# A change to a kernel

A Trainium2 kernel in Tile. Each change is traced through the code before it is run; then its result is given, and at the end why.

## The inputs

From the reference program:

~~~python
D_MODEL = 1024
BATCH = 1
SEQ = 512
DEPTH = 1
MEM_LEN = 256
CONV_W = D_MODEL
CONV_K = 3
SB_HEADS = 8
SB_HEAD_DIM = 128
SB_W = SB_HEADS * SB_HEAD_DIM
Q_BLOCK = 128
X_HEADS = 4
X_HEAD_DIM = D_MODEL // X_HEADS
D_FF = 2816
RMS_EPS = 1e-6
PROJ_SIZES = (CONV_W, CONV_W, CONV_W, SB_W, SB_W, SB_W, D_MODEL, D_MODEL)
kernel_name = 'hybrid_conv_stickbreak_macaron_layer'
_drawn_inputs = setup_inputs
def setup_inputs(seed: int = 0) -> dict:
    key = jax.random.key(seed)
    ks = jax.random.split(key, 21)
    f32 = jnp.float32
    def dense(k, shape):
        return jax.random.normal(k, shape, f32) * (shape[0] ** -0.5)
    def gain(k):
        return 1.0 + 0.01 * jax.random.normal(k, (D_MODEL,), f32)
    return {
        'x': jax.random.normal(ks[0], (BATCH, SEQ, D_MODEL), f32),
        'mem': jax.random.normal(ks[1], (BATCH, MEM_LEN, D_MODEL), f32),
        'g_ffn1': gain(ks[2]),
        'w_ffn1_gu': dense(ks[3], (D_MODEL, 2 * D_FF)),
        'w_ffn1_down': dense(ks[4], (D_FF, D_MODEL)),
        'g_mix': gain(ks[5]),
        'w_in': dense(ks[6], (D_MODEL, sum(PROJ_SIZES))),
        'b_gate': 0.01 * jax.random.normal(ks[7], (2 * D_MODEL,), f32),
        'conv_w': jax.random.normal(ks[8], (CONV_K, CONV_W), f32) * (CONV_K ** -0.5),
        'w_conv_out': dense(ks[9], (CONV_W, D_MODEL)),
        'w_attn_out': dense(ks[10], (SB_W, D_MODEL)),
        'w_o': dense(ks[11], (D_MODEL, D_MODEL)),
        'g_cross': gain(ks[12]),
        'g_mem': gain(ks[13]),
        'w_cq': dense(ks[14], (D_MODEL, D_MODEL)),
        'w_ckv': dense(ks[15], (D_MODEL, 2 * D_MODEL)),
        'w_co': dense(ks[16], (D_MODEL, D_MODEL)),
        'g_ffn2': gain(ks[17]),
        'w_ffn2_gu': dense(ks[18], (D_MODEL, 2 * D_FF)),
        'w_ffn2_down': dense(ks[19], (D_FF, D_MODEL)),
        'g_final': gain(ks[20]),
    }
def setup_inputs(seed=0):
    import zlib
    import numpy as np
    out = dict(_drawn_inputs(seed))
    spreads = {}
    factors = {'g_ffn1': 8.0,
     'g_mix': 6.147,
     'b_gate': 33.378,
     'g_cross': 64.0,
     'g_mem': 64.0,
     'g_ffn2': 64.0,
     'g_final': 34.837}
    for name, (base, spread) in spreads.items():
        noise = np.random.default_rng([zlib.crc32(name.encode()), seed]).standard_normal(out[name].shape)
        drawn = base * np.exp(spread * noise) if base else spread * noise
        out[name] = __import__('jax').numpy.asarray(drawn.astype(out[name].dtype))
    for name, factor in factors.items():
        out[name] = (out[name] * factor).astype(out[name].dtype)
    return out
~~~

## The kernel

This version passes the check below. Parts that the changes do not touch are left out, as marked.

~~~python
from contextlib import ExitStack, contextmanager
import concourse.bass as bass
import concourse.tile as tile
from concourse import mybir
from concourse._compat import with_exitstack
from concourse.masks import make_identity
F32 = mybir.dt.float32
F32R = mybir.dt.float32r
I32 = mybir.dt.int32
AF = mybir.ActivationFunctionType
ALU = mybir.AluOpType
AX = mybir.AxisListType
P = 128
S = 512
D = 1024
KC = D // P
M = 256
FF = 2816
FC = FF // P
HEADS = 8
XH = 4
EPS = 1e-6
G_FFN1, G_MIX, G_CROSS, G_MEM, G_FFN2 = (8 * i for i in range(5))
B_GC, B_GS = 40, 48
CW = 56
NCONST = 80
BLOCKS = tuple((n, min(512, FF - n)) for n in range(0, FF, 512))
def _pairs():
    out = []
    for n, w in BLOCKS:
        c, m = n // P, w // P // 2
        out += [(c + j, c + m + j) for j in range(m)]
    return out
PAIRS = _pairs()
UP = (1, 2, 5, 3, 6, 7, 4)
DOWN = (1, 5, 6, 3, 7, 2, 4)
BANK = {1: "A", 2: "B", 3: "C", 4: "A", 5: "C", 6: "A", 7: "A"}
OPENS = (1, 2, 5)
SIDE = (1, 2, 4, 7, 6, 5, 3)
WIDE = 1408
AHEAD = 2
UNITS_AHEAD, LOADS_AHEAD = 4, 5
@with_exitstack
def layer_kernel(ctx, tc, xt, xr, memt, consts, g_final, w_gu1, w_dn1, w_dt1, w_qk, w_v, w_cx, w_cb, w_gate,
                 w_mix, w_o, w_ck, w_cv, w_cq, w_co, w_gu2, w_dn2, w_dt2, out):
    nc = tc.nc
    cpool = ctx.enter_context(tc.tile_pool(name="cpool", bufs=1))
    spool = ctx.enter_context(tc.tile_pool(name="spool", bufs=4))
    psum = ctx.enter_context(tc.tile_pool(name="psum", bufs=8, space=bass.MemoryType.PSUM))
    dram = ctx.enter_context(tc.tile_pool(name="dram", bufs=1, space=bass.MemoryType.DRAM))
    kept = ctx.enter_context(tc.tile_pool(name="kept", bufs=1))
    KEPT = dict(x1=((P, 1024), 4), whi=((P, 1024), 3), wlo=((P, 1024), 3), E=((P, 4, S), 2), A=((P, S), 8),
                first=((P, 1024), 2))
    pools = {}
    def kept_tile(tag, dt=F32):
        shape, n = KEPT[tag]
        return kept.tile(list(shape), dt, tag=tag, name=nm(tag), bufs=n)
    @contextmanager
    def phase(**bufs):
        with ExitStack() as s:
            for name, n in bufs.items():
                pools[name] = s.enter_context(tc.tile_pool(name=nm(name), bufs=n, reuse_waits="tile"))
            yield
    names = {}
    def nm(base):
        names[base] = names.get(base, 0) + 1
        return f"{base}{names[base]}"
    def act_tile(dt=F32):
        return pools["a"].tile([P, S], dt, tag="a", name=nm("a"))
    def front():
        out = [(kept_tile("A", F32R), kept_tile("A", F32R)) for _ in range(4)]
        for _ in range(2):
            t = kept_tile("E", F32R)
            out += [(t[:, 0, :], t[:, 1, :]), (t[:, 2, :], t[:, 3, :])]
        return out
    def wide_tile(dt=F32):
        return pools["a"].tile([P, WIDE], dt, tag="Z", name=nm("w"), bufs=3)
    def bank(shape=(P, S)):
        return psum.tile(list(shape), F32, tag="ps", name=nm("ps"))
    def zbank():
        return psum.tile([P, S], F32, tag="ps", name=nm("z"))
    cst = cpool.tile([P, NCONST], F32, name="cst")
    def col(base, i):
        return cst[:, base + i:base + i + 1]
    ident = cpool.tile([P, P], F32, name="ident")
    ones = cpool.tile([P, P], F32, name="ones")
    nc.gpsimd.memset(ones, 1.0)
    scratch = spool.tile([P, 1], F32, tag="scratch", name="scratch", bufs=1)
    nc.scalar.activation(scratch, ones[:, :1], AF.Copy)
    warm = zbank()
    for _ in range(8):
# ... lines 92 to 94 left out
    def dma(out_, in_, queue="sync", **kw):
        engine = getattr(nc, queue)
        if queue in last:
            with tc.issue_after(last[queue].ins):
                last[queue] = engine.dma_start(out=out_, in_=in_, **kw)
        else:
            last[queue] = engine.dma_start(out=out_, in_=in_, **kw)
    def mul(out_, a, b):
        nc.vector.tensor_tensor(out=out_, in0=a, in1=b, op=ALU.mult)
    def split_hi(hi, src, scale=None):
        if scale is None:
            nc.scalar.activation(hi, src, AF.Copy)
        else:
            nc.scalar.activation(hi, src, AF.Copy, scale=scale)
    def split_lo(lo, src, hi, scale=None):
        if scale is None:
            nc.vector.tensor_tensor(out=lo, in0=src, in1=hi.bitcast(F32), op=ALU.subtract)
        else:
            nc.vector.scalar_tensor_tensor(out=lo, in0=src, scalar=scale, in1=hi.bitcast(F32),
                                           op0=ALU.mult, op1=ALU.subtract)
    def split(src, scale=None, room=None):
        hi, lo = room or (act_tile(F32R), act_tile(F32R))
        split_hi(hi, src, scale)
        split_lo(lo, src, hi, scale)
        return hi, lo
    def split_narrow(src, scale=None):
        t = act_tile(F32R)
        hi, lo = t[:, :M], t[:, M:]
        split_hi(hi, src, scale)
        split_lo(lo, src, hi, scale)
        return hi, lo
    def split_some(src, c):
        hi = act_tile(F32R)
        lo = act_tile(F32R)
        split_hi(hi[:, c], src[:, c])
        split_lo(lo[:, c], src[:, c], hi[:, c])
        return hi, lo
    def mm3(ps, wh, wl, xh, xl, first, last, **kw):
        nc.tensor.matmul(ps, wh, xh, start=first, stop=False, **kw)
        nc.tensor.matmul(ps, wh, xl, start=False, stop=False, **kw)
        nc.tensor.matmul(ps, wl, xh, start=False, stop=last, **kw)
    prog = []
    def step(fn, block=None, half=0, width=P):
        prog.append((fn, block, half, width))
    def run():
# ... lines 140 to 145 left out
        def load():
            block = blocks[len(raws)]
            raws.append([])
            for half in range(2):
                raw = kept_tile("x1")
                dma(raw, block[:, half * 1024:(half + 1) * 1024])
                raws[-1].append(raw)
        def prepare(n):
            _, block, half, width = prog[n]
            at = next(i for i, b in enumerate(blocks) if b is block)
            while len(raws) < min(at + 2, len(blocks)):
                load()
            hi, lo = kept_tile("whi", F32R), kept_tile("wlo", F32R)
            src = raws[at][half]
            split_hi(hi, src)
            split_lo(lo, src, hi)
            parts[n] = tuple(t.rearrange("p (k c) -> p k c", c=width) for t in (hi, lo))
        ready = used = 0
        for n, (fn, block, _, _) in enumerate(prog):
# ... lines 165 to 174 left out
    held = []
    def evacuate(fn):
        if held:
            held.append(fn)
        else:
            fn()
    def hold():
        held.append(None)
    def release():
        fns = held[1:]
        held.clear()
        for fn in fns:
            fn()
    def tile_step(block, half, xs, evac, n=S, k0=0, ktot=KC, box=None):
        box = {} if box is None else box
        def fn(hi, lo):
            nk = hi.shape[1]
            if k0 == 0:
                box["ps"] = bank((P, n))
            ps = box["ps"]
            for k in range(nk):
                mm3(ps, hi[:, k, :], lo[:, k, :], *xs[k0 + k], k0 + k == 0, k0 + k == ktot - 1)
            if k0 + nk == ktot:
                evacuate(lambda: evac(ps))
        step(fn, block, half)
    def rows_steps(blocks, xs, ntok, evac):
        ps = {}
        for q in range(4):
            def fn(hi, lo, q=q):
                for t in range(ntok):
                    if q == 0:
                        ps[t] = bank()
                    c = slice(t * P, (t + 1) * P)
                    for k in range(2):
                        kk = 2 * q + k
                        xh, xl = xs[kk]
                        nc.tensor.matmul(ps[t], xh[:, c], hi[:, k, :], start=kk == 0, stop=False)
                        nc.tensor.matmul(ps[t], xh[:, c], lo[:, k, :], start=False, stop=False)
                        nc.tensor.matmul(ps[t], xl[:, c], hi[:, k, :], start=False, stop=kk == KC - 1)
                    if q == 3:
                        evacuate(lambda t=t: evac(t, ps[t]))
            step(fn, blocks[q // 2], q % 2, 512)
    class Norm:
        def __init__(self, n=S, room=act_tile):
            self.n, self.acc, self.room = n, None, room
        def square(self, h):
            sq = self.room()[:, :self.n]
            nc.scalar.activation(sq, h, AF.Square)
            return sq
        def add(self, h):
            sq = self.square(h)
            if self.acc is None:
                self.acc = sq
            else:
                nc.vector.tensor_tensor(out=self.acc, in0=self.acc, in1=sq, op=ALU.add)
        def reduce(self, last=None):
            nt = self.n // P
            ps = zbank()
            parts = [self.acc] if last is None else [self.acc, last]
            for part in parts:
                for t in range(nt):
                    nc.tensor.matmul(ps[:, t:t + 1], part[:, t * P:(t + 1) * P], ones[:, 0:1],
                                     start=part is self.acc and t == 0, stop=part is parts[-1],
                                     skip_group_check=True)
            self.newton(ps[:, :nt])
        def newton(self, sums):
            nt = self.n // P
            v = spool.tile([P, nt], F32, tag="nv", name=nm("nv"))
            nc.vector.tensor_scalar(out=v, in0=sums, scalar1=1.0 / D, scalar2=EPS, op0=ALU.mult, op1=ALU.add)
            yi = spool.tile([P, nt], I32, tag="nyi", name=nm("nyi"))
            nc.vector.tensor_scalar(out=yi, in0=v.bitcast(I32), scalar1=1, scalar2=None,
                                    op0=ALU.logical_shift_right)
            y0 = spool.tile([P, nt], I32, tag="ny0", name=nm("ny0"))
            nc.vector.tensor_scalar(out=y0, in0=yi, scalar1=-1.0, scalar2=float(0x5F3759DF),
                                    op0=ALU.mult, op1=ALU.add)
            y = y0.bitcast(F32)
            for _ in range(3):
                a = spool.tile([P, nt], F32, tag="na", name=nm("na"))
                nc.vector.scalar_tensor_tensor(out=a, in0=y, scalar=-0.5, in1=y, op0=ALU.mult, op1=ALU.mult)
                b = spool.tile([P, nt], F32, tag="nb", name=nm("nb"))
                nc.vector.tensor_tensor(out=b, in0=a, in1=v, op=ALU.mult)
                y2 = spool.tile([P, nt], F32, tag="ny", name=nm("ny"), bufs=8)
                nc.vector.scalar_tensor_tensor(out=y2, in0=b, scalar=1.5, in1=y, op0=ALU.add, op1=ALU.mult)
                y = y2
            self.cols = y
        def diagonal(self):
            self.dg = act_tile(F32R), act_tile(F32R)
            for t in range(self.n // P):
                hi, lo = (d[:, t * P:(t + 1) * P] for d in self.dg)
                y = self.cols[:, t:t + 1]
                nc.vector.tensor_scalar(out=hi, in0=ident, scalar1=y, scalar2=None, op0=ALU.mult)
                nc.vector.scalar_tensor_tensor(out=lo, in0=ident, scalar=y, in1=hi.bitcast(F32),
                                               op0=ALU.mult, op1=ALU.subtract)
        def spread(self, copy=None):
            ps = zbank()[:, :self.n]
            for i, d in enumerate(self.dg):
                nc.tensor.matmul(ps, ones_r, d[:, :self.n], start=i == 0, stop=i == 1)
            self.row = act_tile()[:, :self.n]
            if copy is None:
                nc.vector.tensor_copy(out=self.row, in_=ps)
            else:
                copy(self.row, ps)
        def spread_and_release(self):
            self.diagonal()
            self.spread()
            release()
    class Unit:
        def __init__(self, fn, need=-1, ready=lambda: True):
            self.fn, self.need, self.parts, self.ready = fn, need, None, ready
    class Plan:
        def __init__(self):
            self.steps, self.units, self.loads, self.loaded = [], [], [], 0
            self.behind = ()
        def step(self, fn):
            self.steps.append((fn, None))
        def load(self, fn):
            self.loads.append(fn)
            return len(self.loads) - 1
        def unit(self, fn, need, **kw):
            self.units.append(Unit(fn, need, **kw))
            return self.units[-1]
        def start_loads(self, upto):
            while self.loaded < min(upto, len(self.loads)):
                self.loads[self.loaded]()
                self.loaded += 1
        def run(self):
            made = 0
            place = {id(u): n for n, u in enumerate(self.units)}
            for fn, last in self.steps:
                if last is not None:
                    while made < min(place[id(last)] + 1 + UNITS_AHEAD, len(self.units)):
                        x = self.units[made]
                        if not x.ready():
                            break
                        self.start_loads(x.need + 1 + (LOADS_AHEAD if x.need not in (0, 1, 2, 3) else 2))
                        x.parts = x.fn()
                        made += 1
                fn()
    class Weights:
        STARTS = {"x1": 0, "x2": 3, "x3": 2}
        def __init__(self, plan, tiles, n, chain, tags):
            self.plan, self.src, self.n, self.t, self.at, self.chain, self.tags = plan, tiles, n, {}, {}, chain, tags
            self.size = [q[0].shape[-1] for q in tiles]
        def load(self, x, u):
            def fn():
                t = weight_tile(self.tags[x] + ("b" if u >= 4 and x != "x2" else ""))[:, :self.size[u]]
                dma(t, self.src[u][self.STARTS[x]], "gpsimd" if place in self.plan.behind else "sync")
                self.t[x, u] = t
            place = self.at[x, u] = self.plan.load(fn)
        EARLY = {1: ("x1", 1), 2: ("x2", None), 5: ("x1", "x3", "x1"), 3: ("x3", 1), 6: ("x1", "x1", "x2"),
                 7: ("x3", None), 4: ("x2", None)}
        LATE = {**EARLY, 2: ("x2", "x2", "x1"), 6: ("x1", None), 4: ("x1", None)}
        DMA_ONLY = {**EARLY, 5: ("x1", 2), 6: ("x1", 3), 4: ("x1", None)}
        def unit(self, i, u):
            tiles = [x for x in self.chain[i] if isinstance(x, str)]
            return self.plan.unit(lambda: self.make(i, u), max(self.at[x, u] for x in tiles))
        def make(self, i, u):
            x, *then = self.chain[i]
            x = self.t[x, u]
            parity["n"] += 1
            hi, lo = (weight_tile(tag + ("" if parity["n"] % 5 < 3 else "b"), F32R) for tag in ("whi", "wlo"))
            m = self.size[u]
            split_hi(hi[:, :m], x)
            split_lo(lo[:, :m], x, hi[:, :m])
            if len(then) == 2:
                src, dst = (self.t[k, u] for k in then)
                nc.vector.tensor_tensor(out=dst, in0=dst, in1=src, op=ALU.add)
            elif then[0] is not None:
                dma(x, self.src[u][then[0]], "gpsimd", accum_op=ALU.add)
            return [(hi[:, j:j + self.n], lo[:, j:j + self.n]) for j in range(0, m, self.n)]
    def mm_strassen(ps, sides, units, first, last, **kw):
        parts = [x for u in units for x in u.parts]
        for k, ((ah, al), (bh, bl)) in enumerate(zip(sides, parts)):
            nc.tensor.matmul(ps, ah, bh, start=first and k == 0, stop=False, **kw)
            nc.tensor.matmul(ps, ah, bl, start=False, stop=False, **kw)
            nc.tensor.matmul(ps, al, bh, start=False, stop=last and k == len(parts) - 1, **kw)
    xbufs = dict(x1b=2, x2=3, x3=4, x3b=2, whib=2, wlob=2)
    parity = {"n": 0}
    def weight_tile(tag, dt=F32):
        if tag in KEPT:
            return kept_tile(tag, dt)
        return pools["w"].tile([P, 1024], dt, tag=tag, name=nm(tag), bufs=xbufs[tag])
    def side_tile(dt=F32R, tag="side"):
        return pools["s"].tile([P, 1024], dt, tag=tag, name=nm("s"), bufs={"side": 8, "raw": 4}[tag])
    def up(g, r, w_gu, begin, source, norm):
        plan, parts = Plan(), {}
        plan.behind = (4, 5, 6, 7)
        spilled = [dram.tile([P, 7, min(4, len(PAIRS) - a), 256], F32, name=nm("spilled"))
                   for a in range(0, len(PAIRS), 4)]
        def half(t):
            return t.rearrange("p (k c) -> p k c", c=256)
        box = {}
        def operands():
            x = [kept_tile("E") for _ in range(2)]
            box["s3"], box["s4"] = x[0][:, :, 256:], x[1][:, :, :256]
            for k in range(2):
                src = source[:, 4 * k:4 * k + 4, :] if source is not None else x[k]
                box["a11" if k == 0 else "a12"], box["a21" if k == 0 else "a22"] = src[:, :, :256], src[:, :, 256:]
            return x
        def sums():
            a11, a21, a12, a22 = (box[k] for k in ("a11", "a21", "a12", "a22"))
            t, v, w = (half(side_tile(F32, "raw")) for _ in range(3))
            for k in range(4):
                nc.scalar.activation(t[:, k], a21[:, k], AF.Copy, scale=col(g, k))
            nc.gpsimd.tensor_tensor(out=box["s3"], in0=a11, in1=a21, op=ALU.subtract)
            for out_, x, g0, y, op in ((v, a22, 4, t, ALU.subtract), (w, a11, 0, v, ALU.add),
                                       (box["s4"], a12, 4, w, ALU.subtract)):
                for k in range(4):
                    nc.vector.scalar_tensor_tensor(out=out_[:, k], in0=x[:, k], scalar=col(g, g0 + k), in1=y[:, k],
                                                   op0=ALU.mult, op1=op)
            box.update(v=v, w=w)
        def make_side(i):
            if i == 5:
                sums()
            src, gains = {1: ("a11", 0), 2: ("a12", 4), 5: ("v", None), 3: ("s4", None), 6: ("w", None),
                          7: ("s3", 0), 4: ("a22", 4)}[i]
            src = box[src]
            hi, lo = (kept_tile("first", F32R), kept_tile("first", F32R)) if i == 1 else [
                side_tile(tag="raw" if i in (7, 4) else "side") for _ in range(2)]
            parts[i] = hi, lo
            if gains is None:
                sign = -1.0 if i in (3, 6) else None
                split_hi(half(hi), src, sign)
                split_lo(half(lo), src, half(hi), sign)
            else:
                for k in range(4):
                    gain = col(g, gains + k)
                    split_hi(half(hi)[:, k], src[:, k], gain)
                    split_lo(half(lo)[:, k], src[:, k], half(hi)[:, k], gain)
            if i == 5:
                norm()
        def evac_of(n):
            a = {}
            def copy(key, ps, scale=1.0, func=AF.Copy):
                a[key] = kept_tile("A")[:, :n]
                nc.scalar.activation(a[key], ps, func, scale=scale)
            def add(key, ps, op):
                nc.vector.tensor_tensor(out=a[key], in0=a[key], in1=ps, op=op)
            def gate(t):
                nc.vector.scalar_tensor_tensor(out=a["g", t], in0=a["g", t], scalar=r.cols[:, t:t + 1],
                                               in1=a.pop(("u", t)), op0=ALU.mult, op1=ALU.mult)
            def evac(i, t, ps):
                t2 = t + 2
                if i == 1:
                    copy(("g", t), ps)
                elif i == 2:
                    add(("g", t), ps, ALU.add)
                    nc.scalar.activation(a["g", t], a["g", t], AF.Silu, scale=r.cols[:, t:t + 1])
                elif i == 5:
                    copy(("u", t2), ps, -1.0)
                elif i == 3:
                    copy(("u", t), ps, -1.0)
                elif i == 6:
                    add(("u", t), ps, ALU.subtract)
                    gate(t)
                elif i == 7:
                    add(("u", t2), ps, ALU.subtract)
                elif i == 4:
                    copy(("g", t2), ps, r.cols[:, t2:t2 + 1], AF.Silu)
                    gate(t2)
            return a, evac
        def turn(a, j, m, place):
            e = kept_tile("E").rearrange("p k (a c) -> p (k a) c", c=256)
            for c, (chunk, order) in enumerate(((j, (2, 3, 0, 1)), (j + m, (0, 1, 2, 3)))):
                ps = bank()
                for n, t in enumerate(order):
                    nc.tensor.transpose(out=ps[:, n * P:(n + 1) * P], in_=a["g", t][:, chunk * P:(chunk + 1) * P],
                                        identity=ident)
                nc.scalar.activation(e[:, 2 * c:2 * c + 2, :].rearrange("p k c -> p (k c)"), ps, AF.Copy)
            nc.vector.tensor_tensor(out=e[:, 4:7:2, :], in0=e[:, 1:4:2, :],
                                    in1=e[:, 0:1, :].to_broadcast([P, 2, 256]), op=ALU.subtract)
            nc.vector.tensor_tensor(out=e[:, 5, :], in0=e[:, 6, :], in1=e[:, 1, :], op=ALU.add)
            nc.vector.tensor_tensor(out=e[:, 7, :], in0=e[:, 5, :], in1=e[:, 2, :], op=ALU.subtract)
            if place < len(PAIRS) - 1:
                nc.gpsimd.dma_start(out=spilled[place // 4][:, :, place % 4, :], in_=e[:, 1:, :])
            else:
                box["e"] = e
        place, late, row = 0, None, 0
        for b, (_, n) in enumerate(BLOCKS):
            per = 1024 // n
            units = 4 // per
            w = Weights(plan, [[w_gu[row + q * units + u] for q in range(4)] for u in range(units)], n,
                        Weights.EARLY if b else Weights.DMA_ONLY,
                        dict(x1="x2" if b == 1 else "x1", x2="x2" if b > 1 else "x1", x3="x3"))
            row += 4 * units
            for x in w.STARTS:
                for u in range(units):
                    w.load(x, u)
            a, evac = evac_of(n)
            turns = dict(zip((1, 2) if n == 512 else (2, 3), late)) if late is not None else {}
            if b == 0:
                plan.step(lambda: begin(plan, operands()))
            banks = {}
            def product(i, us, t, banks, n, evac):
                opens, name = i in OPENS, (BANK[i], t)
                if opens:
                    banks[name] = bank((P, n))
                ps = banks[name]
                sides = [tuple(x[:, k * 256 + t * P:k * 256 + (t + 1) * P] for x in parts[i]) for k in range(4)]
                mm_strassen(ps, sides, us, opens, True, skip_group_check=not opens)
                evac(i, t, ps)
            for p, i in enumerate(UP):
                if p in turns:
                    plan.step(turns[p])
                if b == 0:
                    plan.unit(lambda i=i: make_side(i), -1)
                us = [w.unit(i, u) for u in range(units)]
                for t in range(2):
                    plan.steps.append((lambda i=i, us=us, t=t, banks=banks, n=n, evac=evac:
                                       product(i, us, t, banks, n, evac), us[-1]))
            m = n // P // 2
            late = [lambda a=a, j=j, m=m, p=place + j: turn(a, j, m, p) for j in range(m)]
            place += m
        plan.run()
        def last_pair():
            late[0]()
            return box["e"]
        return spilled, last_pair
    def down(spilled, last_pair, res, w_dn, w_dt, before, done, between={}):
        plan, n, last = Plan(), len(PAIRS), {}
        tiles = [[w_dn[q * (n // 2) + u] for q in range(4)] for u in range(n // 2)] + [[w_dt[q] for q in range(4)]]
        w = Weights(plan, tiles, 512, Weights.LATE, dict(x1="x3", x2="x2", x3="x1"))
        banks = {}
        def side(i, a, m):
            box = {}
            def load():
                few = min(m, n - 1 - a)
                box["raw"] = side_tile(F32, "raw")[:, :few * 256]
                dma(box["raw"], spilled[a // 4][:, SIDE.index(i), :few, :].rearrange("p n c -> p (n c)"))
            def make():
                sign = -1.0 if i == 6 else None
                hi, lo = (side_tile(F32R)[:, :m * 256] for _ in range(2))
                few = box["raw"].shape[-1]
                split_hi(hi[:, :few], box["raw"], sign)
                split_lo(lo[:, :few], box["raw"], hi[:, :few], sign)
                if few < m * 256:
                    src = last["pair"][:, 1 + SIDE.index(i), :]
                    split_hi(hi[:, few:], src, sign)
                    split_lo(lo[:, few:], src, hi[:, few:], sign)
                return hi, lo
            return plan.unit(make, plan.load(load), ready=lambda: a + m < n or "pair" in last)
        def evac(i, t, ps):
            t2 = t + 2
            tok, half, f = {1: (t, 0, 0.5), 2: (t, 0, 0.5), 5: (t2, 1, -0.5), 3: (t, 1, -0.5), 6: (t, 1, -0.5),
                            7: (t2, 1, -0.5), 4: (t2, 0, 0.5)}[i]
            o = res(tok, half)
            nc.vector.scalar_tensor_tensor(out=o, in0=ps.rearrange("p (m c) -> p m c", c=P), scalar=f, in1=o,
                                           op0=ALU.mult, op1=ALU.add)
            done(i, t)
        def product(i, sd, us, a, m, t):
            opens, name = i in OPENS, (BANK[i], t)
            if opens and a == 0:
                banks[name] = bank()
            ps = banks[name]
            sides = [tuple(x[:, k * 256 + t * P:k * 256 + (t + 1) * P] for x in sd.parts) for k in range(m)]
            mm_strassen(ps, sides, us, opens and a == 0, a + m == n, skip_group_check=not opens)
            if a + m == n:
                evac(i, t, ps)
        cuts = list(range(0, n, 4))
        order = [(i, a) for i in DOWN for a in cuts]
        for place, (i, a) in enumerate(order):
            if place == 1:
                plan.step(lambda: last.update(pair=last_pair()))
            if place < 4:
                plan.step(lambda place=place: before(place))
            m = min(a + 4, n) - a
            parts = range(a // 2, (a + m + 1) // 2)
            for x, first in (("x1", 1), ("x3", 5), ("x2", 2)):
                if i == first:
                    for u in parts:
                        w.load(x, u)
            sd = side(i, a, m)
            us = [w.unit(i, u) for u in parts]
            for t in range(2):
                plan.steps.append((lambda i=i, sd=sd, us=us, a=a, m=m, t=t: product(i, sd, us, a, m, t), us[-1]))
            if (i, a) in between:
                plan.step(between[i, a])
        plan.run()
    h_all = cpool.tile([P, KC, S // P, P], F32, name="h")
    h = [h_all[:, k].rearrange("p t c -> p (t c)") for k in range(KC)]
    def residual(tok, half):
        return h_all[:, 4 * half:4 * half + 4, tok, :]
    r1, rm = Norm(), Norm()
    xm, room = [None] * KC, []
    def load_x(plan, x):
        def quarter(k, s_):
            dma(x[k][:, :, s_:s_ + 256], xt[4 * k:4 * k + 4, :, s_:s_ + 256].rearrange("k p s -> p k s"))
        dma(cst, consts, "gpsimd")
        quarter(0, 0)
        plan.start_loads(2)
        quarter(1, 0)
        plan.start_loads(4)
        quarter(0, 256)
        quarter(1, 256)
    def squares_of(tok, half, sums):
        sq = side_tile(F32, "raw")[:, :S]
        nc.scalar.activation(sq.rearrange("p (k c) -> p k c", c=P), residual(tok, half), AF.Square,
                             accum_out=sums[:, 4 * half + tok:4 * half + tok + 1])
    def add_halves(sums, n=4):
        both = spool.tile([P, n], F32, tag="both", name=nm("both"))
        nc.vector.tensor_tensor(out=both, in0=sums[:, :n], in1=sums[:, 4:4 + n], op=ALU.add)
        return both
    def norm1():
        dma(h_all, xr, "gpsimd")
        sums = spool.tile([P, 8], F32, tag="sums1", name="sums0", bufs=2)
        for tok in range(4):
            for half in range(2):
                squares_of(tok, half, sums)
        r1.newton(add_halves(sums))
    turned = {}
    def turn_tokens(ms, ts):
        for m in ms:
            if m not in turned:
                turned[m] = bank()
        for t in ts:
            for m in ms:
                nc.tensor.transpose(out=turned[m][:, t * P:(t + 1) * P], in_=h_all[:, m, t, :], identity=ident)
    def split_turned(ms):
        for m in ms:
            ps = turned.pop(m)
            xm[m] = split(ps, col(G_MIX, m), room[(m + 4) % KC])
            nc.scalar.activation(h[m], ps, AF.Copy)
    with phase(s=1, w=1):
        up_done = up(G_FFN1, r1, w_gu1, load_x, None, norm1)
        sums = spool.tile([P, 8], F32, tag="sums1", name="sums1", bufs=2)
        def squares(i, t):
            part = {2: (t, 0), 3: (t, 1), 7: (t + 2, 1), 4: (t + 2, 0)}.get(i)
            if part is not None:
                squares_of(*part, sums)
        def upper():
            room.extend(front())
            for m in range(4, KC):
                turn_tokens([m], range(4))
                split_turned([m])
        down(*up_done, residual, w_dn1, w_dt1, lambda place: None, squares,
             {(2, 8): upper, (4, 4): lambda: turn_tokens(range(4), (0, 1))})
        rm.newton(add_halves(sums))
    mixer_pools = phase(a=43, c=1)
    mixer_pools.__enter__()
    fence = pools["c"].tile([P, S], F32, name="fence")
    ceil = pools["c"].tile([P, S], F32, name="ceil")
    ones_r = pools["c"].tile([P, P], F32R, name="ones_r")
    negones = pools["c"].tile([P, P], F32R, name="negones")
    negtri = pools["c"].tile([P, P], F32R, name="negtri")
    nc.vector.tensor_scalar(out=ones_r, in0=ones, scalar1=1.0, scalar2=None, op0=ALU.mult)
    def late_constants():
        nc.gpsimd.memset(fence, 1.0)
        nc.gpsimd.affine_select(out=fence[:, :P], in_=fence[:, :P], pattern=[[1, P]], compare_op=ALU.is_gt,
                                fill=0.0, base=0, channel_multiplier=-1)
        nc.gpsimd.affine_select(out=fence[:, 2 * P:], in_=fence[:, 2 * P:], pattern=[[1, 2 * P]],
                                compare_op=ALU.is_gt, fill=0.0, base=-P, channel_multiplier=-1)
        tri = act_tile()[:, :P]
        nc.gpsimd.affine_select(out=tri, in_=ones, pattern=[[-1, P]], compare_op=ALU.is_ge, fill=0.0,
                                base=0, channel_multiplier=1)
        nc.vector.tensor_scalar(out=negones, in0=ones, scalar1=-1.0, scalar2=None, op0=ALU.mult)
        nc.vector.tensor_scalar(out=negtri, in0=tri, scalar1=-1.0, scalar2=None, op0=ALU.mult)
        nc.vector.tensor_scalar(out=ceil, in0=fence, scalar1=1.0e4, scalar2=-1.0e4, op0=ALU.mult, op1=ALU.add)
    row2 = act_tile()
    qk = {}
    def ev_q(hd, ps):
        f = act_tile()
        nc.vector.scalar_tensor_tensor(out=f, in0=ps, scalar=float(P) ** -0.5, in1=rm.row,
                                       op0=ALU.mult, op1=ALU.mult)
        qk["q", hd] = split(f)
    def ev_k(hd, ps):
        f = act_tile()
        mul(f, ps, rm.row)
        qk["k", hd] = split(f)
    qk_blocks = [w_qk[hd] for hd in range(HEADS)]
    def q_step(hd):
        tile_step(qk_blocks[hd], 0, xm, lambda ps: ev_q(hd, ps))
    def k_step(hd):
        tile_step(qk_blocks[hd], 1, xm, lambda ps: ev_k(hd, ps))
    vs = {}
    def values(half):
        def ev(t, ps):
            vs[half, t] = split(ps, rm.cols[:, t:t + 1])
        rows_steps(w_v[half], xm, 4, ev)
    places = {0: (0, slice(0, S), slice(0, S)), 1: (1, slice(P, S), slice(P, S)),
              2: (2, slice(0, 256), slice(256, S)), 3: (2, slice(256, S), slice(256, S))}
    spans = {0: slice(0, S), 1: slice(P, S), 2: slice(0, S)}
    starts = {0: 0, 1: S, 2: 896}
    regions = {0: slice(0, S), 1: slice(S, 896), 2: slice(896, WIDE)}
    fenced = {0: P, 1: P, 2: S}
    zs, sps, ys, yc = {}, {}, [], []
    def scores(hd):
        qh, ql = qk.pop(("q", hd))
        kh, kl = qk.pop(("k", hd))
        z = zs[hd] = {b: zbank() for b in (2, 1, 0)}
        for j in (3, 2, 1, 0):
            b, c, cq = places[j]
            ck = slice(j * P, (j + 1) * P)
            mm3(z[b][:, c], kh[:, ck], kl[:, ck], qh[:, cq], ql[:, cq], j != 2, True, skip_group_check=j == 2)
        t = wide_tile()
        for b in (2, 1, 0):
            nc.scalar.activation(t[:, regions[b]], z[b][:, spans[b]], AF.Abs)
        nc.scalar.activation(t, t, AF.Exp, scale=-1.0)
        nc.scalar.activation(t, t, AF.Ln, bias=1.0)
        for b in (2, 1, 0):
            tb = t[:, regions[b]]
            nc.vector.scalar_tensor_tensor(out=tb, in0=z[b][:, spans[b]], scalar=0.0, in1=tb,
                                           op0=ALU.max, op1=ALU.add)
            f = fenced[b]
            mul(tb[:, :f], tb[:, :f], fence[:, :f])
        hi, lo = wide_tile(F32R), wide_tile(F32R)
        split_hi(hi, t)
        split_lo(lo, t, hi)
        later = act_tile()
        nc.vector.tensor_tensor(out=later[:, 256:], in0=t[:, 896:1152], in1=t[:, 1152:], op=ALU.add)
        after1 = split_some(later, slice(256, S))
        nc.vector.tensor_tensor(out=later[:, 256:], in0=later[:, 256:], in1=t[:, 640:896], op=ALU.add)
        nc.vector.tensor_copy(out=later[:, P:256], in_=t[:, S:640])
        after0 = split_some(later, slice(P, S))
        sps[hd] = t, (hi, lo), (after0, after1)
    av = {}
    def sticks(hd):
        z = zs.pop(hd)
        t, sp, after = sps.pop(hd)
        for b in (2, 1, 0):
            if b == 2:
                sums = [(slice(256, S), negtri, sp, slice(1152, WIDE)), (slice(0, 256), negones, sp, slice(1152, WIDE)),
                        (slice(0, 256), negtri, sp, slice(896, 1152))]
            else:
                c = slice((b + 1) * P, S)
                sums = [(c, negones, after[b], c), (spans[b], negtri, sp, regions[b])]
            for co, lhs, src, ci in sums:
                for part in range(2):
                    nc.tensor.matmul(z[b][:, co], lhs, src[part][:, ci], start=False,
                                     stop=part == 1 and lhs is negtri, skip_group_check=True)
            f = slice(spans[b].start, spans[b].start + fenced[b])
            nc.vector.tensor_tensor(out=z[b][:, f], in0=z[b][:, f], in1=ceil[:, :fenced[b]], op=ALU.min)
            nc.scalar.activation(t[:, regions[b]], z[b][:, spans[b]], AF.Exp)
        ah, al = sp
        split_hi(ah, t)
        split_lo(al, t, ah)
        av[hd] = ah, al
    def gather(hd, late):
        y = bank()
        ah, al = av.pop(hd)
        for j in range(4):
            b, c, cq = places[j]
            c = slice(starts[b] + c.start - spans[b].start, starts[b] + c.stop - spans[b].start)
            vh, vl = vs[hd // 4, j]
            vc = slice((hd % 4) * P, (hd % 4 + 1) * P)
            mm3(y[:, cq], vh[:, vc], vl[:, vc], ah[:, c], al[:, c], j == 0, j == 3)
        if late:
            f = act_tile()
            nc.scalar.activation(f, y, AF.Copy)
            ys.append(f)
        else:
            ys.append(split(y))
    cv = {}
    def ev_cc(ps):
        cv["t"] = act_tile()
        mul(cv["t"], ps, row2)
    def ev_cx(c, ps):
        p = cv["t"]
        mul(p, ps, p)
        s = act_tile()
        nc.vector.tensor_scalar(out=s, in0=p, scalar1=col(CW, 16 + c), scalar2=None, op0=ALU.mult)
        nc.vector.scalar_tensor_tensor(out=s[:, 1:], in0=p[:, :S - 1], scalar=col(CW, 8 + c), in1=s[:, 1:],
                                       op0=ALU.mult, op1=ALU.add)
        nc.vector.scalar_tensor_tensor(out=s[:, 2:], in0=p[:, :S - 2], scalar=col(CW, c), in1=s[:, 2:],
                                       op0=ALU.mult, op1=ALU.add)
        mul(s, s, rm.row)
        cv["s"] = s
    def ev_cb(late, ps):
        s = cv["s"]
        mul(s, ps, s)
        yc.append(s if late else split(s))
    gates = {}
    def ev_gate(m, j, ps, sig=True):
        t = act_tile()
        mul(t, ps, rm.row)
        gates[m, j] = t
        if sig:
            sigmoid(m, j)
    def sigmoid(m, j):
        nc.scalar.activation(gates[m, j], gates[m, j], AF.Sigmoid, bias=col((B_GC, B_GS)[j], m))
    gate_blocks = [w_gate[m] for m in range(KC)]
    def gate_step(m, j, sig=True):
        tile_step(gate_blocks[m], j, xm, lambda ps: ev_gate(m, j, ps, sig))
    LATE = 5
    step(hold)
    first = {}
    def first_part(j, ks, hi=None, lo=None):
        if hi is not None:
            first[j] = bank(), hi, lo
        ps, hi, lo = first[j]
        for k in ks:
            mm3(ps, hi[:, k, :], lo[:, k, :], *xm[k], k == 4, k == 3)
        if ks[0] == 0:
            evacuate(lambda: (ev_q, ev_k)[j](0, ps))
    step(lambda: turn_tokens(range(4), (2,)))
    step(lambda hi, lo: first_part(0, range(4, KC), hi, lo), qk_blocks[0], 0)
    def lower():
        turn_tokens(range(4), (3,))
        split_turned(range(4))
# ... lines 773 to 799 left out
    def split_late(i):
        for lst in (ys, yc):
            t = kept_tile("first", F32R) if i == 0 else None
            lst[i] = split(lst[i], room=None if t is None else (t[:, :S], t[:, S:]))
# ... lines 804 to 809 left out
    def ev_conv_out(m, ps):
        mul(gates[m, 0], gates[m, 0], ps)
    def ev_attn_out(m, ps):
        g, f = gates.pop((m, 1)), gates.pop((m, 0))
        mul(g, g, ps)
        nc.vector.tensor_tensor(out=f, in0=f, in1=g, op=ALU.add)
        mg.append(split(f))
# ... lines 817 to 821 left out
    def after_mixer(m, ps):
        nc.vector.tensor_tensor(out=h[m], in0=ps, in1=h[m], op=ALU.add)
        if not xc:
            room[:] = front()
        xc.append(split(h[m], col(G_CROSS, m), room[m]))
        rc.add(h[m])
    mx, rmem = [], Norm(M)
    def load_mem():
        for half in range(2):
            t = kept_tile("x1").rearrange("p (k c) -> p k c", c=M)
            dma(t, memt[:, half * 1024:(half + 1) * 1024].rearrange("p (k c) -> p k c", c=M))
            mx.append(t)
    def split_mem():
        raw = list(mx)
        mx.clear()
        for k in range(KC):
            t = raw[k // 4][:, k % 4, :]
            mx.append(split_narrow(t, col(G_MEM, k)))
            rmem.add(t)
# ... lines 841 to 853 left out
    def scales():
        rc.reduce()
        for name, f in (("pos", float(M) ** -0.5), ("neg", -float(M) ** -0.5)):
            scl[name] = spool.tile([P, 4], F32, tag=name, name=name, bufs=1)
            nc.vector.tensor_scalar(out=scl[name], in0=rc.cols, scalar1=f, scalar2=None, op0=ALU.mult)
    def ev_ck(ps):
        f = act_tile()[:, :M]
        mul(f, ps, rmem.row)
        kts.append(split_narrow(f))
# ... lines 863 to 871 left out
    def ev_cq(c, ps):
        cq[c] = split(ps)
    cq_blocks = [w_cq[u] for u in range(XH)]
    def cq_steps(hd):
        for j in range(2):
            tile_step(cq_blocks[hd], j, xc, lambda ps, c=2 * hd + j: ev_cq(c, ps))
    def softmax(hd):
        for two in range(2):
# ... lines 880 to 886 left out
            mxt = spool.tile([P, 2], F32, tag="mxt", name=nm("mxt"))
            nc.vector.reduce_max(out=mxt, in_=sc.rearrange("p (i m) -> p i m", m=M), axis=AX.X)
            nb = spool.tile([P, 2], F32, tag="nb1", name=nm("nb1"))
            mul(nb, mxt, scl["neg"][:, 2 * two:2 * two + 2])
            e = act_tile()
            sm = spool.tile([P, 2], F32, tag="sm", name=nm("sm"))
# ... lines 893 to 895 left out
            rec = spool.tile([P, 2], F32, tag="rec", name=nm("rec"))
# ... lines 897 to 901 left out
    def turn(hd):
        pt = [bank(), bank()]
        for t in range(4):
            for mc in range(2):
                nc.tensor.transpose(out=pt[mc][:, t * P:(t + 1) * P], in_=es[hd, t][:, mc * P:(mc + 1) * P],
                                    identity=ident)
        pts[hd] = [split(ps) for ps in pt]
    def mix(hd):
        for c in range(2):
            po = bank()
            dcol = hd * 2 + c
            vc = slice((dcol % 4) * P, (dcol % 4 + 1) * P)
            for mc in range(2):
                vh, vl = vm[dcol // 4, mc]
                mm3(po, vh[:, vc], vl[:, vc], *pts[hd][mc], mc == 0, mc == 1)
            os_[dcol] = split(po)
    def cross_values(half):
        def ev(t, ps):
            vm[half, t] = split(ps, rmem.cols[:, t:t + 1])
        rows_steps(w_cv[half], mx, 2, ev)
# ... lines 922 to 940 left out
    def after_cross(m, ps):
        nc.vector.tensor_tensor(out=h[m], in0=ps, in1=h[m], op=ALU.add)
        rf.add(h[m])
# ... lines 944 to 949 left out
    with phase(s=1, w=1):
# ... lines 951 to 953 left out
        sums2 = spool.tile([P, 8], F32, name="sums2", bufs=1)
        def turn_back(place):
            for m in (2 * place, 2 * place + 1):
                ps = bank()
                for t in range(4):
                    nc.tensor.transpose(out=ps[:, t * P:(t + 1) * P], in_=h[m][:, t * P:(t + 1) * P], identity=ident)
                nc.scalar.activation(h[m], ps, AF.Copy)
        def squares2(i, t):
            part = {2: (t, 0), 3: (t, 1), 7: (t + 2, 1), 4: (t + 2, 0)}.get(i)
            if part is not None:
                squares_of(*part, sums2)
            if i in (2, 4):
                finish(part[0])
        def finish(tok):
            ro = Norm(P)
            both = spool.tile([P, 1], F32, tag="both", name=nm("both"))
# ... lines 970 to 982 left out
def _tiles(w):
    import numpy as np
    k, n = w.shape
    return np.ascontiguousarray(
        w.reshape(k // P, P, n // 256, 2, P).transpose(2, 1, 3, 0, 4).reshape(n // 256, P, -1))
def _paired(a, b):
    import numpy as np
    k, n = a.shape
    both = np.stack([w.reshape(k // P, P, n // P, P).transpose(2, 1, 0, 3) for w in (a, b)], axis=2)
    return np.ascontiguousarray(both.reshape(n // P, P, -1))
def _quads(w, k1, k2, n1, n2, two):
    import numpy as np
    out = []
    for ks, (n, m) in ((k1, n1), (k1, n2), (k2, n2), (k2, n1)):
        q = np.stack([w[c * P:(c + 1) * P, n:n + m] for c in ks])
        out.append(q.reshape(len(ks) // two, two, P, m).transpose(0, 2, 1, 3).reshape(-1, P, two * m))
    return np.concatenate(out)
def _up(w):
    import numpy as np
    k1, k2 = range(KC // 2), range(KC // 2, KC)
    return np.concatenate([_quads(w, k1, k2, (n, m), (FF + n, m), 1024 // m) for n, m in BLOCKS])
def _down(w):
    k1, k2 = ([p[i] for p in PAIRS] for i in range(2))
    even = len(PAIRS) // 2 * 2
    return (_quads(w, k1[:even], k2[:even], (0, 512), (512, 512), 2),
            _quads(w, k1[even:], k2[even:], (0, 512), (512, 512), 1))
def _halves(w):
    import numpy as np
    n = w.shape[1] // 512
    return np.ascontiguousarray(w.reshape(2, 4, P, n, 512).transpose(3, 0, 2, 1, 4).reshape(n, 2, P, 2048))
def kernel(**inputs):
# ... lines 1014 to 1018 left out
    def chan(a):
        return a.reshape(-1, P).T
# ... lines 1021 to 1051 left out
    for name, a in arrays.items():
        a = np.ascontiguousarray(a)
        feed[f"in_{name}"] = a
        args.append(nc.dram_tensor(f"in_{name}", a.shape, mybir.dt.from_np(a.dtype), kind="ExternalInput").ap())
    args.append(nc.dram_tensor("out_t", (S // P, P, D), F32, kind="ExternalOutput").ap())
# ... lines 1057 to 1061 left out
~~~

## The check

Each version is built for the chip and then run in the instruction-level simulator with its race detector on. The run must end, and the outputs must be finite and agree with the reference within bounds. A version can fail by a data race, a semaphore race, a deadlock, NaN or inf, wrong values, a read of memory that it has not written, or a refusal by the build. The simulator fills memory that was never written with NaN and refuses most reads of bytes that still belong to an earlier tile. Tile gives a tile its slot at its first write; tiles of one tag take their slots in the order in which the code first writes them, while other ready work may be reordered; a deadlock over slots is found when the kernel is built. The race detector takes semaphore waits and drains, with what follows from them, as order. Queue order serves between TensorE's matmuls and transposes, except in the row-tile case below; on another engine it does not order a compute instruction's write after an earlier compute instruction's read, whatever the distance. It also counts as data races, when nothing orders them, two engines on one PSUM bank and 32-partition quadrant, reads included; two matmuls from different row tiles of one tiling mode into one bank and quadrant; and two Pool instructions in which different Q7 cores both read or both write the same 16 partitions, the cores being counted from each operand's start partition. A wait on an engine's compute instruction covers its earlier compute instructions. Most reads of SBUF or PSUM bytes last written under another tensor's name are refused, padding included.

## Change 1, to the kernel above

~~~diff
--- before.py
+++ after.py
@@ -373,7 +373,7 @@
             return x
         def sums():
             a11, a21, a12, a22 = (box[k] for k in ("a11", "a21", "a12", "a22"))
-            t, v, w = (half(side_tile(F32, "raw")) for _ in range(3))
+            t, v, w = (half(side_tile(F32)) for _ in range(3))
             for k in range(4):
                 nc.scalar.activation(t[:, k], a21[:, k], AF.Copy, scale=col(g, k))
             nc.gpsimd.tensor_tensor(out=box["s3"], in0=a11, in1=a21, op=ALU.subtract)
@@ -390,7 +390,7 @@
                           7: ("s3", 0), 4: ("a22", 4)}[i]
             src = box[src]
             hi, lo = (kept_tile("first", F32R), kept_tile("first", F32R)) if i == 1 else [
-                side_tile(tag="raw" if i in (7, 4) else "side") for _ in range(2)]
+                side_tile(tag="raw" if i in (2, 5) else "side") for _ in range(2)]
             parts[i] = hi, lo
             if gains is None:
                 sign = -1.0 if i in (3, 6) else None
~~~

### Trace

1. The diff, in order.
   - Hunk 1, `sums`: `t, v, w` move from tag `raw` (4 slots) to `side` (8 slots). Shape [P, 1024] F32 is unchanged.
   - Hunk 2, `make_side`: the pairs of sides 2 and 5 now take `raw`, and those of 3, 6, 7, 4 take `side`. Side 1 stays in `first`. Shapes, PSUM and DMA are untouched.

2. Lifetimes of the pairs. `if b == 0: plan.unit(lambda i=i: make_side(i), -1)` makes each side once per `up`. `product` reads `parts[i]` in every block. `BLOCKS` steps 0, 512, ..., 2560, so there are six blocks, the last 256 wide. The pair of side 2 is therefore still read by matmuls of block 5, and so is the pair of side 5. None of these slots can be released before the last block's products of that side.

3. Tag `side`, in make order 1, 2, 5, 3, 6, 7, 4. Make 5 writes t, v, w (3 tiles). Make 3 brings the count to 5 and make 6 to 7. Make 7 asks for tiles 8 and 9, and make 4 for 10 and 11.
   Do 11 requests overrun 8 slots? t is last read in computing v. v is last read by the split of side 5, and w by the split of side 6. All three are dead by make 7, leaving 8 long-lived tiles for 3, 6, 7, 4. Eight slots hold them exactly, so this count closes.

4. Tag `raw`, same order. Make 2 takes slots 0 and 1. Make 5 takes 2 and 3. All four are now long-lived by step 2. Is there any other user of `raw` while `up` runs? Yes: `if i == 5: norm()` ends make 5, and `norm1` calls `squares_of` 8 times, each doing `sq = side_tile(F32, "raw")[:, :S]`. The first `sq` is the fifth `raw` tile and finds no free slot.
   Before the change, t, v, w and sq shared `raw`. t and v died early, so sq had slots to cycle through while w was held. The long-lived pairs of 7 and 4 came only after the eight sq tiles.

5. Where `norm1` falls in program order. In block 0, `per` = 1024 // 512 = 2 and `units` = 2. The unit list runs make1, two weight units, make2, two weight units, make5, so make5 has index 6. The step for product 1 has its last unit at index 2 and makes units up to 2 + 1 + 4 = 7, that is indices 0 to 6. So `norm1` is issued before any product, and its eight sq tiles precede everything that could free a `raw` slot.

6. Could the scheduler simply delay the squares until block 5 has read sides 2 and 5? That depends on whether those products can run without the norm. `nc.scalar.activation(sq..., AF.Square, accum_out=sums...)` fills `sums`, then `r1.newton(add_halves(sums))` gives `r.cols`.
   In block 0, `evac(2, t)` scales Silu by `r.cols`. `evac(6, t)` runs `gate`, which reads `r.cols`. `evac(4, t)` does `copy(("g", t2), ps, r.cols[...], AF.Silu)`. All of these wait on the squares.

7. Can the matmuls get past block 0 anyway? `a[key] = kept_tile("A")` has 8 slots. Block 0 writes g0, g1 (product 1), u2, u3 (5), u0, u1 (3), and then g2, g3 (4), which need `r.cols`. The tiles of one tag are first written in code order, so block 1's first `A` tile comes after g2 and g3, and those never get written.
   Block 0's banks named `"A"` also stay held, because product 4's evacuation reads them with `r.cols`. Block 1 may open a few of the 8 banks, but its `copy(("g", t), ps)` cannot run, so its banks stay occupied too. Blocks 2 to 5 never obtain banks, and the last read of the pairs of 2 and 5 never happens.

8. The cycle in full: sq waits for a `raw` slot. That slot waits for block 5's products of side 2 or 5. Those wait for banks and `A` tiles, which wait for `r.cols`, which waits for sq. No engine choice or reordering breaks it, since every edge is a data or slot dependency.

9. Remaining places. In `down`, side loads use `raw` and hi/lo pairs use `side`, unchanged. Operand legality holds too: both tags already carried F32R pairs, and SBUF inputs to ScalarE, VectorE and GpSimd keep their shapes. Pool sizes do not change, so no space question arises.

10. Weighing: one fault was found, certain on every schedule, and it concerns slots only, so it would be met when the kernel is built, before any values exist. The forecast is a deadlock over the `raw` slots in the first `up`.

Verdict before the run: it deadlocks (chance of passing: 3 in 100).

### Result

The version deadlocked.

~~~text
DeadlockException: Deadlock detected!
Tile s9_181 (needed by I-182, InstActivation from kernel.py::571) is waiting for a slot of tag 'raw' of pool 's1' (bufs=4); all of that tag's slots are held by s2_135, s3_136, s7_175, s8_176.
Tile x24_535 (needed by I-536, InstDMACopy from kernel.py::99) is waiting for a slot of tag 'x2' of pool 'w1' (bufs=3); all of that tag's slots are held by x21_297, x22_299, x23_499.
Tile whib9_653 (needed by I-655, InstActivation from kernel.py::106) is waiting for a slot of tag 'whib' of pool 'w1' (bufs=2); all of that tag's slots are held by whib7_501, whib8_537.
Tile whi14_601 (needed by I-603, InstActivation from kernel.py::106) is waiting for a slot of tag 'whi' of pool 'kept' (bufs=3); all of that tag's slots are held by whi11_495, whi12_544, whi13_596.
If the tiles on a line above must be live at the same time, raise bufs= for their tag or give some of them another tag.
  line 1057, in kernel: with tile.TileContext(nc) as tc:
~~~

## Trying a fix

Step 4 found this fault. `s9_181` is `norm1`'s first `sq`; the `raw` holders `s2_135`, `s3_136` are side 2's pair and `s7_175`, `s8_176` side 5's. At most one pair may hold `raw` before those squares; the second must be made later, as side 4's is.

~~~diff
--- before.py
+++ after.py
@@ -391,5 +391,5 @@
             src = box[src]
             hi, lo = (kept_tile("first", F32R), kept_tile("first", F32R)) if i == 1 else [
-                side_tile(tag="raw" if i in (2, 5) else "side") for _ in range(2)]
+                side_tile(tag="raw" if i in (2, 4) else "side") for _ in range(2)]
             parts[i] = hi, lo
             if gains is None:
~~~

Side 2 leaves two `raw` slots for the eight squares, and side 4 takes them afterwards. In `side`, t, v, w and pair 5 make five; pair 3 makes seven. Pair 6 uses the eighth slot and one freed by t or v, while w stays live. Pair 7 then fits after w, giving exactly eight. Shapes and pool sizes stay. The exact fit, and a possible later fault hidden by the first, are the remaining risks; both look small. Chance of passing: 91 in 100.

The patched version passed the check.

The run bears out that the slots of `raw` and `side` suffice for the patched version, which was not run on a chip. The patch cures the fault. It gives up two moves of the change: side 5's pair returns to `side` and side 4's to `raw`. "At most one pair may hold `raw`" and "must be made later" bind only while the squares draw from `raw` and `raw` has four slots; the tag of `sq` in `squares_of` is another place to mend.

## Why change 1 failed

The rule is that tiles live together need a slot each, and that tiles of one tag are first written in code order. It comes from the check's description and the message's advice on `bufs`. Before the change, the long-lived pairs in `raw` were made only after the squares, so no last reader of an earlier `raw` tile depended on `r.cols`. The other three message lines are likely the weight pipeline stalled behind the same cycle.

On a chip. The build stops while the instructions are being ordered, so no program exists and nothing reaches a chip.

The trace in hindsight. The forecast was right. Step 4 decided it, by noticing that `norm1` draws eight `sq` tiles from `raw` between makes 5 and 3; steps 6 and 7 closed the cycle through `r.cols`. Step 3 holds: `sums` also reads w for `box["s4"]`, but that read is in make 5, so the split of side 6 remains w's last read. The patched version shows that moving side 5's pair out of `raw` and side 4's into it is enough, with `t, v, w` left in `side`.

To carry over. When a change moves long-lived tiles into another tag, list every helper that draws from that tag while they live, and look for tiles first written after the long-lived ones whose results the long-lived tiles' last readers depend on. Check that enough slots are left for as many of those as must be live at once.
